# A change to a kernel

A Trainium2 kernel in Tile. Each change is traced through the code before it is run; then its result is given, and at the end why.

## The inputs

From the reference program:

~~~python
D_MODEL = 1024
BATCH = 1
SEQ = 512
DEPTH = 1
HEAD_DIM = 64
N_FOX_HEADS = 8
N_DIL_HEADS = 8
FOX_WIDTH = N_FOX_HEADS * HEAD_DIM
DIL_WIDTH = N_DIL_HEADS * HEAD_DIM
MIX_WIDTH = FOX_WIDTH + DIL_WIDTH
IN_WIDTH = 3 * FOX_WIDTH + N_FOX_HEADS + 3 * DIL_WIDTH
DILATION_PATTERNS = ((128, 1), (512, 4), (2048, 16))
Q_BLOCK = 128
RMS_EPS = 1e-6
NEG_INF = -1e30
PEER_HEADS = 8
PEER_NKEYS = 128
PEER_EXPERTS = PEER_NKEYS * PEER_NKEYS
PEER_TOPK = 16
PEER_QDIM = 256
PEER_HALF = PEER_QDIM // 2
PEER_CHUNK = 128
N_RET_HEADS = 8
RET_HEAD_DIM = D_MODEL // N_RET_HEADS
RET_WIDTH = N_RET_HEADS * RET_HEAD_DIM
RET_CHUNK = 128
ROPE_BASE = 10000.0
CONV_WIDTH = D_MODEL
CONV_GROUPS = 8
CONV_K = 3
FFN_HIDDEN = -(-8 * D_MODEL // (3 * 256)) * 256
EPS = 1e-6
N_MOD = 6
IN_SPLITS = [RET_WIDTH, RET_WIDTH, RET_WIDTH, RET_WIDTH,
             CONV_WIDTH, CONV_WIDTH, CONV_WIDTH,
             D_MODEL, D_MODEL]
IN_COLS = sum(IN_SPLITS)
_drawn_inputs = setup_inputs
def setup_inputs(seed=0):
    out = dict(first_inputs(seed))
    for name, value in second_inputs(seed + 1).items():
        if name != "x":
            out[name + "_2"] = value
    return out
def setup_inputs(seed=0):
    import zlib
    import numpy as np
    out = dict(_drawn_inputs(seed))
    spreads = {}
    factors = {'b_forget': 23.696,
     'ada_b_2': 3.128,
     'norm_mix_g_2': 8.0,
     'ret_w_out_2': 2.751,
     'norm_ffn_g_2': 64.0,
     'final_norm_g_2': 7.828}
    for name, (base, spread) in spreads.items():
        noise = np.random.default_rng([zlib.crc32(name.encode()), seed]).standard_normal(out[name].shape)
        drawn = base * np.exp(spread * noise) if base else spread * noise
        out[name] = __import__('jax').numpy.asarray(drawn.astype(out[name].dtype))
    for name, factor in factors.items():
        out[name] = (out[name] * factor).astype(out[name].dtype)
    return out
~~~

## The kernel

This version passes the check below. Parts that the changes do not touch are left out, as marked.

~~~python
from contextlib import ExitStack, contextmanager
import numpy as np
import concourse.bass as bass
import concourse.tile as tile
from concourse import mybir
from concourse._compat import with_exitstack
F32 = mybir.dt.float32
F32R = mybir.dt.float32r
BF16 = mybir.dt.bfloat16
I32 = mybir.dt.int32
U32 = mybir.dt.uint32
AF = mybir.ActivationFunctionType
OP = mybir.AluOpType
AX = mybir.AxisListType
T = 512
D = 1024
KD = 8
NTB = 4
NH = 8
HD = 64
HB = 22
NEXP = 16384
EPS = 1e-6
NEG = -1e30
LOW = -3.0e38
FP16 = mybir.dt.float16
ND = 3
GT = ND * 128
GSCALE = 2.0 ** 14
LEAD = 34
FAR = 20
NA = 5
LQ = (3,)
LU = (3,)
MT = 3
PACE = 1.0
ME = 8
MG = 1
GB = 8
VT = 3
NROW = 3
CAND = [(a, 16 // (a + 1)) for a in range(16)]
NCAND = sum(n for _, n in CAND)
def f32(ap):
    return ap.bitcast(F32)
def some(ap, s):
    return ap.rearrange("p (b t) -> p b t", t=128)[:, s]
ALL = slice(0, 4)
HALF = (slice(0, 2), slice(2, 4))
TAIL = (slice(0, 4, 3), slice(1, 3))
class Stats:
    def __init__(self, b):
        self.b = b
        self.ps = b.bank("at", "st")
        self.sum = b.tmp.tile([128, T], F32, tag="sum", bufs=1, name="sum")
        self.first = True
    def add(self, k, x, s=ALL):
        b, nc = self.b, self.b.nc
        sq = self.sum if k == 0 else b.tmp.tile([128, T], F32, tag="sq", bufs=2, name="sq")
        nc.scalar.activation(some(sq, s), some(x, s), AF.Square)
        if 0 < k < KD - 1:
            nc.vector.tensor_tensor(some(self.sum, s), some(self.sum, s), some(sq, s), OP.add)
        if k >= KD - 2:
            src = sq if k == KD - 1 else self.sum
            for tb in range(NTB)[s]:
                nc.tensor.matmul(self.ps[:, tb:tb + 1], lhsT=src[:, tb * 128:tb * 128 + 128], rhs=b.mean_w,
                                 start=self.first, stop=k == KD - 1, skip_group_check=True)
                self.first = False
    def mean(self, s=ALL):
        return self.ps[:, s]
class Builder:
    def __init__(self, ctx, tc, a, out):
        self.nc = tc.nc
        self.tc = tc
        self.a = a
        self.out = out
        ep = ctx.enter_context
        self.const = ep(tc.tile_pool(name="const", bufs=1))
        dram = ep(tc.tile_pool(name="dram", bufs=1, space=bass.MemoryType.DRAM))
        self.dr = {"negc": dram.tile([8, T], F32, name="negc_d"),
                   "gates": dram.tile([128, GT // 16, 128, 16], F32, name="gates_d"),
                   "gel": dram.tile([FAR, 128, GT], F32, name="gel_d")}
        self.big = ep(tc.tile_pool(name="big", bufs=1))
        self.w = ep(tc.tile_pool(name="w", bufs=3))
    @contextmanager
    def phase(self, name, slots, t2, banks, small=2):
        self.nt2, self.banks = t2, banks
        with ExitStack() as s:
            if slots:
                self.act = s.enter_context(self.tc.tile_pool(name="act" + name, bufs=slots, reuse_waits="tile"))
            self.tmp = s.enter_context(self.tc.tile_pool(name="tmp" + name, bufs=2, reuse_waits="tile"))
            self.small = s.enter_context(self.tc.tile_pool(name="small" + name, bufs=small, reuse_waits="tile"))
            self.psp = s.enter_context(self.tc.tile_pool(name="ps" + name, bufs=1, space=bass.MemoryType.PSUM, reuse_waits="tile"))
            yield
    def bank(self, tag, name, shape=(128, 512)):
        return self.psp.tile(list(shape), F32, tag=tag, bufs=self.banks[tag], name=name)
    def slot(self, shape, dt, name):
        return self.act.tile(shape, dt, tag="slot", name=name)
    def mm(self, name="mm"):
        return self.bank("mm", name)
    def t2(self, name, dt=F32, shape=(128, 512)):
        return self.tmp.tile(list(shape), dt, tag="t2", bufs=self.nt2, name=name)
    def wload(self, src, shape, low=None, to=None):
        nc = self.nc
        ws = self.w.tile(shape, F32, tag="ws", bufs=4, name="ws")
        nc.sync.dma_start(ws, src)
        wh, wl = to or (self.w.tile(shape, F32R, tag=n, bufs=3, name=n) for n in ("wh", "wl"))
        nc.scalar.activation(wh, ws, AF.Copy)
        (low or nc.vector).tensor_tensor(wl, ws, f32(wh), OP.subtract)
        return wh, wl
    def mm3(self, out, wh, wl, xh, xl, first, last):
        mm = self.nc.tensor.matmul
        mm(out, lhsT=wh, rhs=xh, start=first, stop=False)
        mm(out, lhsT=wh, rhs=xl, start=False, stop=False)
        mm(out, lhsT=wl, rhs=xh, start=False, stop=last)
    def proj_chunk(self, out, src, xh, xl, nk=KD, per=None, low=None):
        per = per or nk
        for k0 in range(0, nk, per):
            n = min(per, nk - k0)
            wh, wl = self.wload(src[:, k0:k0 + n, :], [128, n, 128], low)
            for k in range(n):
                self.mm3(out, wh[:, k], wl[:, k], xh[:, k0 + k], xl[:, k0 + k],
                         k0 + k == 0, k0 + k == nk - 1)
    def proj_nat(self, dst, src, xh, xl, copy, tags, tbs=range(NTB)):
        mm = self.nc.tensor.matmul
        acc = [self.bank(t, "nat") for t in tags]
        for b in range(4):
            wh, wl = self.wload(src[b], [128, 2, 512])
            for tb, o in zip(tbs, acc):
                t = slice(tb * 128, tb * 128 + 128)
                for j in range(2):
                    k = 2 * b + j
                    mm(o, lhsT=xh[:, k, t], rhs=wh[:, j], start=k == 0, stop=False)
                    mm(o, lhsT=xh[:, k, t], rhs=wl[:, j], start=False, stop=False)
                    mm(o, lhsT=xl[:, k, t], rhs=wh[:, j], start=False, stop=k == KD - 1)
            if b < 3:
                yield
        for tb, o in zip(tbs, acc):
            copy(tb, dst[:, tb], o)
        yield
    def split(self, hi, lo, src):
        self.nc.scalar.activation(hi, src, AF.Copy)
        self.nc.vector.tensor_tensor(lo, src, f32(hi), OP.subtract)
    def rsqrt(self, ms, name, eps=EPS):
        nc = self.nc
        v, w, y, t = (self.small.tile(list(ms.shape), F32, name=f"{name}{i}") for i in range(4))
        nc.vector.tensor_scalar(v, ms, float(eps), None, op0=OP.add)
        nc.vector.tensor_scalar(t.bitcast(I32), v.bitcast(I32), 1, None, op0=OP.logical_shift_right)
        nc.vector.tensor_scalar(y.bitcast(I32), t.bitcast(I32), -1.0, float(0x5F3759DF), op0=OP.mult, op1=OP.add)
        nc.vector.tensor_scalar(w, v, -0.5, None, op0=OP.mult)
        for _ in range(3):
            nc.vector.tensor_tensor(t, y, y, OP.mult)
            nc.vector.tensor_tensor(t, t, w, OP.mult)
            nc.vector.scalar_tensor_tensor(y, t, 1.5, y, op0=OP.add, op1=OP.mult)
        return y
    def spread(self, r, p=None):
        n = r.shape[1]
        if p is None:
            p = self.bank("at", "spread", (128, 4, 128))
        for i in range(n):
            self.nc.tensor.transpose(p[:, i], r[:, i:i + 1].to_broadcast([128, 128]), self.ident)
        return p[:, :n]
    def consts(self):
        nc, a, c = self.nc, self.a, self.const
        self.hT = self.big.tile([128, KD, T], F32, name="hT")
        self.xh = self.big.tile([128, KD, T], F32R, name="xh")
        self.xl = self.big.tile([128, KD, T], F32R, name="xl")
        self.xt = self.big.tile([128, D], F32, name="xt")
        self.mean_w = c.tile([128, 1], F32, name="mean_w")
        nc.vector.memset(self.mean_w, 1.0 / D)
        self.vec = c.tile([128, a["vecs"].shape[1]], F32, name="vec")
        nc.scalar.dma_start(self.vec, a["vecs"])
        self.ones1 = c.tile([128, 1], F32, name="ones1")
        nc.vector.memset(self.ones1, 1.0)
        o = self.a["vec_off"]
        self.v = {n: self.vec[:, o[n]:o[n] + w] for n, w in self.a["vec_w"].items()}
    def consts2(self):
        nc, a, c = self.nc, self.a, self.const
        self.ident = c.tile([128, 128], F32, name="ident")
        nc.sync.dma_start(self.ident, a["k_ident"])
        tri = c.tile([128, 128], F32, name="tri")
        nc.sync.dma_start(tri, a["k_tri"])
        self.bf = c.tile([8, 1], F32, name="bf")
        nc.sync.dma_start(self.bf, a["b_forget"])
        self.identb = c.tile([128, 128], BF16, name="identb")
        nc.vector.tensor_copy(self.identb, self.ident)
        self.tri = c.tile([128, 128], BF16, name="trib")
        nc.vector.tensor_copy(self.tri, tri)
    def ada(self, j):
        nc, a = self.nc, self.a
        if j == 0:
            self.cs = self.const.tile([128, KD], F32, name="cs")
            nc.scalar.activation(self.cs, self.v["c"], AF.Silu)
            self.mod = self.const.tile([128, 48], F32, name="mod")
        acc = self.tmp.tile([128, D], F32, tag="fa", bufs=2, name="ada")
        for k in range(KD):
            w = self.w.tile([128, D], F32, tag="ws", bufs=4, name="ws")
            nc.sync.dma_start(w, a["ada_w"][j, k])
            f = self.cs[:, k:k + 1]
            if k == 0:
                nc.scalar.activation(acc, w, AF.Copy, scale=f)
            elif k < NA:
                nc.vector.scalar_tensor_tensor(acc, w, f, acc, op0=OP.mult, op1=OP.add)
            else:
                nc.scalar.activation(w, w, AF.Copy, scale=f)
                nc.gpsimd.tensor_tensor(acc, acc, w, OP.add)
        p = self.bank("pt", "adaps")
        for m in range(8):
            nc.tensor.matmul(p[:, m:m + 1], lhsT=acc[:, m * 128:m * 128 + 128], rhs=self.ones1,
                             start=True, stop=True)
        nc.vector.tensor_tensor(self.mod[:, j * 8:j * 8 + 8], p[:, 0:8],
                                self.v["ada_b"][:, j * 8:j * 8 + 8], OP.add)
        if j == 5:
            self.gs = self.const.tile([128, 16], F32, name="gs")
            for i, (g, sc) in enumerate((("norm_mix_g", 1), ("norm_ffn_g", 4))):
                nc.vector.scalar_tensor_tensor(self.gs[:, i * 8:i * 8 + 8], self.mod[:, sc * 8:sc * 8 + 8], 1.0,
                                               self.v[g], op0=OP.add, op1=OP.mult)
    def norm_split(self, s, g, r, shift=None, each=None, p=None):
        nc = self.nc
        rs = self.spread(r, p)
        for k in range(KD):
            xh, xl = some(self.xh[:, k], s), some(self.xl[:, k], s)
            y = some(self.t2("y"), slice(0, r.shape[1]))
            nc.vector.scalar_tensor_tensor(y, some(self.hT[:, k], s), g[:, k:k + 1], rs, op0=OP.mult, op1=OP.mult)
            if shift is not None:
# ... lines 226 to 232 left out
            if shift is None or k % 2:
                (nc.gpsimd if k % 2 else nc.vector).tensor_tensor(xl, y, f32(xh), OP.subtract)
            if each:
                each(k, y)
    def proj_halves(self, outs, srcs, mid):
        w = [self.wload(i, [128, KD, 128], self.nc.gpsimd) for i in srcs]
        for h in range(2):
            if h:
                mid()
            t = slice(256 * h, 256 * h + 256)
            for o, (wh, wl) in zip(outs, w):
                for k in range(KD):
                    self.mm3(o[:, t], wh[:, k], wl[:, k], self.xh[:, k, t], self.xl[:, k, t], k == 0, k == KD - 1)
    def attention(self):
# ... lines 247 to 252 left out
        r = self.const.tile([128, NTB], F32, name="r1")
# ... lines 254 to 257 left out
        for b in range(4):
# ... lines 259 to 263 left out
            if b == 3:
                self.consts2()
                for k in range(KD):
                    st.add(k, self.hT[:, k])
                nc.vector.tensor_copy(r, self.rsqrt(st.mean(), "n1"))
            next(half[0])
        for _ in range(2):
            next(half[1])
        self.norm_split(ALL, g, r)
        for _ in half[1]:
            pass
        mh = self.slot([128, KD, T], F32R, "mixh")
        ml = self.slot([128, KD, T], F32R, "mixl")
        qk = self.qk(0)
        p = self.mm("fg")
        self.proj_chunk(p, a["w_in_t"][16], xh, xl)
        self.forget(p)
        for c in range(8):
            ahead = self.qk(c + 1) if c < 7 else None
            self.heads(c, *qk, v, mh, ml)
            qk = ahead
            if 1 <= c <= 6:
                self.ada(c - 1)
        self.half1 = self.const.tile([128, 2], F32, name="half1")
        def after(h, st):
            r = self.rsqrt(st.mean(HALF[h]), "n2")
            if h == 0:
                self.norm_split(HALF[0], self.v["norm2_g"], r)
            else:
                nc.vector.tensor_copy(self.half1, r)
        self.resid(a["w_out"], mh, ml, ("mm", "mm"), after)
    def qk(self, c):
        nc, a, xh, xl = self.nc, self.a, self.xh, self.xl
        kind = c // 4
        ks, qh, ql = ([self.tmp.tile([128, T], F32R, tag=f"{n}{i}", name=n) for i in range(2)]
                      for n in ("ks", "qh", "ql"))
        p = self.mm("q")
        self.proj_chunk(p, a["w_in_t"][8 * kind + c % 4], xh, xl)
        for i in range(2):
            u = p[64 * i:64 * i + 64]
            nc.gpsimd.memset(f32(ql[i][64:128]), 0.0)
            nc.scalar.activation(qh[i][0:64], u, AF.Copy, scale=HD ** -0.5)
            nc.scalar.activation(qh[i][64:128], u, AF.Copy, scale=HD ** -0.5)
            nc.vector.scalar_tensor_tensor(ql[i][0:64], u, HD ** -0.5, f32(qh[i][0:64]),
                                           op0=OP.mult, op1=OP.subtract)
        p = self.mm("k")
        self.proj_chunk(p, a["w_in_t"][8 * kind + 4 + c % 4], xh, xl)
        for i in range(2):
            u = p[64 * i:64 * i + 64]
            nc.scalar.activation(ks[i][0:64], u, AF.Copy)
            nc.vector.tensor_tensor(ks[i][64:128], u, f32(ks[i][0:64]), OP.subtract)
        return ks, qh, ql
    def heads(self, c, ks, qh, ql, v, mh, ml):
        nc, a = self.nc, self.a
        fox = c < 4
        den = self.small.tile([128, NTB, 2], F32, name="den")
        o = self.bank("o", "o", (128, NTB, 2, HD))
        bias = []
        for i in range(2):
            h = 2 * (c % 4) + i
            b = self.tmp.tile([128, T], F32, tag="bias", bufs=3, name="bias")
            if fox:
                nc.sync.dma_start(b, self.dr["negc"][h].partition_broadcast(128))
            else:
                nc.sync.dma_start(b, a["k_dil"][:, h])
            bias.append(b)
        for tb in range(NTB):
            n = 128 * (tb + 1)
            w = max(n, 256)
            t = slice(tb * 128, n)
            for i in range(2):
                s = self.bank("at", "s")
                nc.tensor.matmul(s[:, :w], lhsT=qh[i][:, t], rhs=ks[i][:, :w], start=True, stop=False)
                nc.tensor.matmul(s[:, :w], lhsT=ql[i][:, t], rhs=ks[i][:, :w], start=False, stop=not fox)
                if fox:
                    nc.tensor.matmul(s[:, t], lhsT=self.identb, rhs=self.tri, start=False, stop=True)
                b = bias[i][:, :n] if fox else bias[i][:, 512 - n:]
                e = self.tmp.tile([128, T], F32, tag="e", bufs=4, name="e")
                m = self.small.tile([128, 1], F32, tag="m", bufs=4, name="m")
                nc.vector.tensor_tensor_reduce(e[:, :n], s[:, :n], b, scale=-1.0, scalar=3.0e38,
                                               op0=OP.add, op1=OP.min, accum_out=m)
                nc.scalar.activation(e[:, :n], e[:, :n], AF.Exp, bias=m, scale=-1.0, accum_out=den[:, tb, i:i + 1])
                pt = self.bank("pt", "pt", (128, 4, 128))
                for sb in range(tb + 1):
                    nc.tensor.transpose(pt[:, sb], e[:, sb * 128:sb * 128 + 128], self.ident)
                pts = self.tmp.tile([128, 4, 128], F32, tag="pts", bufs=3, name="pts")
                if i:
                    nc.vector.tensor_copy(pts[:, :tb + 1], pt[:, :tb + 1])
                else:
                    nc.scalar.activation(pts[:, :tb + 1], pt[:, :tb + 1], AF.Copy)
                for sb in range(tb + 1):
                    nc.tensor.matmul(o[:, tb, i], lhsT=pts[:, sb],
                                     rhs=v[:, sb, (2 * c + i) * HD:(2 * c + i + 1) * HD],
                                     start=sb == 0, stop=sb == tb)
        rd = self.small.tile([128, NTB, 2], F32, name="rd")
        nc.vector.reciprocal(rd, den)
        mix = self.tmp.tile([128, NTB, 2, HD], F32, tag="mix", bufs=1, name="mix")
        nc.vector.tensor_tensor(mix, o, rd[:, :, :, None].to_broadcast([128, NTB, 2, HD]), OP.mult)
        p = self.bank("pt", "mt")
        for tb in range(NTB):
            nc.tensor.transpose(p[:, tb * 128:tb * 128 + 128], mix[:, tb].rearrange("p i d -> p (i d)"), self.ident)
        self.split(mh[:, c], ml[:, c], p)
    def resid(self, w, xh, xl, tags, after, gate=None):
        nc = self.nc
        st = Stats(self)
        def add(m, p, t, s):
            h = self.hT[:, m, t]
            if gate is None:
                nc.vector.tensor_tensor(h, p[:, t], h, OP.add)
            else:
                nc.vector.scalar_tensor_tensor(h, p[:, t], gate[:, m:m + 1], h, op0=OP.mult, op1=OP.add)
            st.add(m, self.hT[:, m], s)
        n = KD - len(tags)
        for m in range(n):
            p = self.mm("res")
            self.proj_chunk(p, w[m], xh, xl)
            add(m, p, slice(0, T), ALL)
        keep = self.slot([128, KD - n, 2, KD, 128], F32R, "wlast")
        ws = [self.wload(w[m], [128, KD, 128], to=(keep[:, m - n, 0], keep[:, m - n, 1])) for m in range(n, KD)]
        ps = [self.bank(t, "res") for t in tags]
        for h in range(2):
            t = slice(256 * h, 256 * h + 256)
            for m in range(n, KD):
                p, (wh, wl) = ps[m - n], ws[m - n]
                for k in range(KD):
                    self.mm3(p[:, t], wh[:, k], wl[:, k], xh[:, k, t], xl[:, k, t], k == 0, k == KD - 1)
                add(m, p, t, HALF[h])
            after(h, st)
    def forget(self, p):
        nc = self.nc
        f1, f2 = (self.tmp.tile([8, 2, T], F32, tag="fa", bufs=2, name="fg") for _ in range(2))
        z, m, e, u = f1[:, 0], f1[:, 1], f2[:, 0], f2[:, 1]
        nc.vector.tensor_scalar(z, p[0:8], self.bf, None, op0=OP.add)
        nc.vector.scalar_tensor_tensor(m, z, -1.0, z, op0=OP.mult, op1=OP.min)
        nc.scalar.activation(e, m, AF.Exp)
        nc.vector.tensor_scalar(u, e, 1.0, None, op0=OP.add)
        nc.vector.tensor_scalar(m, u, 1.0, None, op0=OP.subtract)
        nc.vector.tensor_tensor(e, e, m, OP.subtract)
        nc.vector.reciprocal(m, u)
        nc.vector.tensor_tensor(e, e, m, OP.mult)
        nc.scalar.activation(m, u, AF.Ln)
        nc.vector.tensor_tensor(e, e, m, OP.add)
        nc.vector.scalar_tensor_tensor(e, z, 0.0, e, op0=OP.min, op1=OP.subtract)
        nc.vector.memset(z, 1.0)
        nc.vector.tensor_tensor_scan(u, z, e, 0.0, op0=OP.mult, op1=OP.add)
        nc.vector.tensor_scalar(z, u, -1.0, None, op0=OP.mult)
        nc.scalar.dma_start(self.dr["negc"], z)
    def queries(self):
        nc, a = self.nc, self.a
        xh, xl = self.xh, self.xl
        xp = {}
        def xt(k, y):
            if k % 4 == 0:
                xp[0] = self.bank("at", "xt")
            nc.tensor.transpose(xp[0][:, k % 4 * 128:k % 4 * 128 + 128], y[:, 1], self.ident)
            if k % 4 == 3:
                nc.scalar.activation(self.xt[:, k // 4 * 512:k // 4 * 512 + 512], xp[0], AF.Copy)
        self.ef = self.big2.tile([128, NTB, 8, 16], F32, name="ef")
        self.g = self.big2.tile([128, NTB, 8, 16], F32, name="g")
        pend = None
        for c in range(16):
            if c % 4 == 0:
                tv = self.small.tile([128, 4, NTB, 16], F32, name="tv")
                ti = self.small.tile([128, 4, NTB, 16], U32, name="ti")
            if c == 0:
                ps = [self.mm("q") for _ in range(3)]
                self.proj_halves(ps, [a["wq"][i] for i in range(3)],
                                 lambda: self.norm_split(HALF[1], self.v["norm2_g"], self.half1, each=xt))
            if c < 3:
                p = ps[c]
            else:
                p = self.mm("q")
                self.proj_chunk(p, a["wq"][c], xh, xl, low=nc.vector if c % 4 in LQ else nc.gpsimd)
            q = self.t2("qc")
            nc.scalar.activation(q, p, AF.Copy)
            sk = self.tmp.tile([128, 128], F32, tag="sk", bufs=3, name="sk")
            nc.sync.dma_start(sk, a["subkeys"][c])
            s = self.bank("at", "sp", (128, 4, 128))
            for tb in range(NTB):
                nc.tensor.matmul(s[:, tb], lhsT=q[:, tb * 128:tb * 128 + 128], rhs=sk,
                                 start=True, stop=True)
            sc = self.tmp.tile([128, 4, 128], F32, tag="sc", bufs=3, name="sc")
            nc.scalar.activation(sc, s, AF.Copy)
            for tb in range(NTB):
                self.top16(sc[:, tb], tv[:, c % 4, tb], ti[:, c % 4, tb])
            self.more(nc.vector if c % 4 in LU else nc.gpsimd)
            if pend is not None:
                next(pend, None)
            if c % 4 == 3:
                pend = self.level2(c // 4, tv, ti)
        for _ in pend:
            for _ in range(MT):
                self.more(nc.gpsimd)
    def level2(self, grp, tv, ti):
        nc = self.nc
        tf = self.small.tile([128, 4, NTB, 16], F32, name="tf")
        nc.scalar.activation(tf, ti, AF.Copy)
        v = tv.rearrange("p (h q) t k -> p h q t k", q=2)
        x = tf.rearrange("p (h q) t k -> p h q t k", q=2)
        x1 = self.small.tile([128, 2, NTB, 16], F32, name="x1")
        nc.scalar.activation(x1, x[:, :, 0], AF.Copy, scale=128.0)
        cand = self.small.tile([128, 2, NTB, NCAND], F32, name="cand")
        cidx = self.small.tile([128, 2, NTB, NCAND], F32, name="cidx")
        o = 0
        for i, n in CAND:
            sh = [128, 2, NTB, n]
            nc.vector.tensor_tensor(cand[:, :, :, o:o + n], v[:, :, 1, :, 0:n],
                                    v[:, :, 0, :, i:i + 1].to_broadcast(sh), OP.add)
            nc.gpsimd.tensor_tensor(cidx[:, :, :, o:o + n], x[:, :, 1, :, 0:n],
                                    x1[:, :, :, i:i + 1].to_broadcast(sh), OP.add)
            o += n
        yield
        cv = self.small.tile([128, 2, NTB, 16], F32, name="cv")
        ci = self.small.tile([128, 2, NTB, 16], U32, name="ci")
        cf = self.small.tile([128, 2, NTB, 16], FP16, name="cf")
        for h in range(2):
            for tb in range(NTB):
                self.top16(cand[:, h, tb], cv[:, h, tb], ci[:, h, tb])
            nc.scalar.activation(cf[:, h], ci[:, h], AF.Copy)
        e = self.small.tile([128, 2, NTB, 16], F32, name="ex")
        nc.vector.tensor_tensor(e, cv, cv[:, :, :, 0:1].to_broadcast([128, 2, NTB, 16]), OP.subtract)
        nc.scalar.activation(e, e, AF.Exp)
        yield
        for h in range(2):
            for tb in range(NTB):
                oh = self.tmp.tile([128, NCAND, 16], FP16, tag="oh", bufs=3, name="oh")
                nc.vector.tensor_tensor(oh, self.iotac, cf[:, h, tb, None, :].to_broadcast([128, NCAND, 16]),
                                        OP.is_equal)
                ov = self.tmp.tile([128, NCAND, 16], F32, tag="ov", bufs=2, name="ov")
                (nc.vector if grp == 3 and tb % 2 else nc.gpsimd).tensor_tensor(ov, oh, cidx[:, h, tb, :, None].to_broadcast([128, NCAND, 16]), OP.mult)
                nc.vector.tensor_reduce(self.ef[:, tb, 2 * grp + h], ov.rearrange("p c k -> p k c"),
                                        axis=AX.X, op=OP.add)
            if h == 0:
                yield
        z = self.small.tile([128, 2, NTB], F32, name="z")
        nc.vector.tensor_reduce(z, e, axis=AX.X, op=OP.add)
        nc.vector.reciprocal(z, z)
        nc.vector.tensor_tensor(self.g[:, :, 2 * grp:2 * grp + 2].rearrange("p t h k -> p h t k"), e,
                                z[:, :, :, None].to_broadcast([128, 2, NTB, 16]), OP.mult)
    def top16(self, s, v, i):
        nc = self.nc
        n = s.shape[-1]
        nc.vector.max(v[:, 0:8], s)
        nc.vector.max_index(i[:, 0:8], v[:, 0:8], s)
        r = self.small.tile([128, 128], F32, tag="rest", bufs=2, name="rest")
        nc.vector.match_replace(r[:, :n], v[:, 0:8], s, LOW)
        nc.vector.max(v[:, 8:16], r[:, :n])
        nc.vector.max_index(i[:, 8:16], v[:, 8:16], r[:, :n])
    def gates(self):
        nc = self.nc
        eu = self.small.tile([128, NTB, 128], U32, bufs=1, name="eu")
        nc.vector.tensor_copy(eu, self.ef.rearrange("p t h k -> p t (h k)"))
        self.eidx = self.big2.tile([128, 128], U32, name="eidx")
        nc.vector.tensor_copy(self.eidx, eu[:, NTB - 1])
        self.gt = self.big2.tile([128, 128], F32, name="gt")
        nc.vector.tensor_copy(self.gt, self.g[:, NTB - 1].rearrange("p h k -> p (h k)"))
        iu = self.small.tile([128, 2, ND, 128], U32, bufs=1, name="iu")
        nc.vector.tensor_scalar(iu[:, 0], eu[:, :ND], 7, None, op0=OP.logical_shift_right)
        nc.vector.tensor_scalar(iu[:, 1], eu[:, :ND], 127, None, op0=OP.bitwise_and)
        iff = self.small.tile([128, 2, ND, 128], F32, bufs=1, name="iff")
        nc.vector.tensor_copy(iff, iu)
        iT = [self.small.tile([128, GT], FP16, bufs=1, name=f"iT{j}") for j in range(2)]
        gT = [self.small.tile([128, GT], FP16, bufs=1, name=f"gT{j}") for j in range(2)]
        for j in range(3):
            p = self.bank("at", "it")
            for tb in range(ND):
                src = iff[:, j, tb] if j < 2 else self.g[:, tb].rearrange("p h k -> p (h k)")
                nc.tensor.transpose(p[:, tb * 128:tb * 128 + 128], src, self.ident)
            if j < 2:
                nc.scalar.activation(iT[j], p[:, :GT], AF.Copy)
            else:
                nc.scalar.activation(gT[0], p[:, :GT], AF.Copy, scale=GSCALE)
                nc.vector.scalar_tensor_tensor(gT[1], p[:, :GT], GSCALE, gT[0], op0=OP.mult, op1=OP.subtract)
        for c in range(GT // 16):
            gs = self.tmp.tile([128, 128, 16], F32, tag="gs", bufs=2, name="gst")
            for q in range(2):
                t0 = 16 * c + 8 * q
                o = [self.tmp.tile([128, 128, 8], FP16, tag=f"o{j}", name=f"o{j}") for j in range(4)]
                def bc(x):
                    return x[:, None, t0:t0 + 8].to_broadcast([128, 128, 8])
                nc.vector.tensor_tensor(o[0], self.iota8, bc(iT[0]), OP.is_equal)
                nc.vector.tensor_tensor(o[1], self.iota8, bc(iT[1]), OP.is_equal)
                nc.vector.tensor_tensor(o[2], o[1], bc(gT[0]), OP.mult)
                nc.gpsimd.tensor_tensor(o[3], o[1], bc(gT[1]), OP.mult)
                for w in range(2):
                    p = self.bank("g", "gp", (128, 4, 128))
                    for t in range(4):
                        i = 4 * w + t
                        nc.tensor.matmul(p[:, t], lhsT=o[0][:, :, i], rhs=o[2][:, :, i], start=True, stop=False)
                        nc.tensor.matmul(p[:, t], lhsT=o[0][:, :, i], rhs=o[3][:, :, i], start=False, stop=True)
                    nc.scalar.activation(gs[:, :, 8 * q + 4 * w:8 * q + 4 * w + 4],
                                         p.rearrange("p t i -> p i t"), AF.Copy, scale=1.0 / GSCALE)
            nc.sync.dma_start(self.gd[:, c], gs)
            if c % MG == 0:
                self.more()
    def more(self, low=None):
        i = self.un
        if i - FAR >= min(128, self.vn + LEAD):
            return
        self.un += 1
        j = i - FAR if i >= FAR else 128 - FAR + i
        h = self.gel.tile([128, GT], F32, tag="gel", bufs=LEAD, name="gel")
        if i < 128:
            self.upart(j, h, low)
        if i < FAR:
            self.nc.sync.dma_start(self.dr["gel"][i], h)
            return
        if i >= 128:
            self.nc.sync.dma_start(h, self.dr["gel"][i - 128])
        self.hid[j] = h
    def upart(self, j, h, low):
        nc = self.nc
        wh, wl = self.wload(self.a["u_blk"][j], [128, KD, 128], low)
        p = self.pu.tile([128, GT], F32, tag="u", bufs=2, name="up")
        for k in range(KD):
            self.mm3(p, wh[:, k], wl[:, k], self.xh[:, k, :GT], self.xl[:, k, :GT], k == 0, k == KD - 1)
        nc.scalar.activation(h, p, AF.Gelu)
    def vprep(self, j, low):
        nc = self.nc
        if j % GB == 0:
            self.gr = self.tmp.tile([128, GT // 16, GB, 16], F32, tag="gr", bufs=2, name="gr")
            nc.sync.dma_start(self.gr, self.gd[:, :, j:j + GB, :])
        w = self.hid.pop(j)
        wv = w.rearrange("p (c t) -> p c t", t=16)
        nc.vector.tensor_tensor(wv, wv, self.gr[:, :, j % GB], OP.mult)
        ah = self.tmp.tile([128, GT], F32R, tag="ah", bufs=VT, name="ah")
        al = self.tmp.tile([128, GT], F32R, tag="al", bufs=VT, name="al")
        self.split(ah, al, w)
        vh, vl = self.wload(self.a["v_blk"][j], [128, D], low)
        return j, ah, al, vh, vl
    def vmul(self, tb, q, j, ah, al, vh, vl):
        mm = self.nc.tensor.matmul
        t = slice(tb * 128, tb * 128 + 128)
        d = slice(q * 512, q * 512 + 512)
        o = self.oacc[2 * tb + q]
        mm(o, lhsT=ah[:, t], rhs=vh[:, d], start=j == 0, stop=False)
        mm(o, lhsT=ah[:, t], rhs=vl[:, d], start=False, stop=False)
        mm(o, lhsT=al[:, t], rhs=vh[:, d], start=False, stop=j == 127)
    def row(self, table, j):
        u = self.tmp.tile([128, D], F32, tag="row", bufs=NROW, name="row")
        self.nc.gpsimd.indirect_dma_start(out=u, out_offset=None, in_=self.a[table],
                                          in_offset=bass.IndirectOffsetOnAxis(ap=self.eidx[:, j:j + 1], axis=0))
        return u
    def gather_step(self, i):
        nc = self.nc
        if i == 0:
            self.hg = self.small.tile([128, 128], F32, bufs=1, name="hg")
            self.wg = self.small.tile([128, 128], F32, bufs=1, name="wg")
            self.acc = self.tmp.tile([128, D], F32, tag="acc", bufs=1, name="acc")
        if i < 128:
            u = self.row("peer_u", i)
            scr = self.tmp.tile([128, D], BF16, tag="scr", bufs=1, name="scr")
            nc.vector.tensor_tensor_reduce(scr, u, self.xt, scale=1.0, scalar=0.0,
                                           op0=OP.mult, op1=OP.add, accum_out=self.hg[:, i:i + 1])
            return
        j = i - 128
        if j == 0:
            nc.scalar.activation(self.wg, self.hg, AF.Gelu)
            nc.vector.tensor_tensor(self.wg, self.wg, self.gt, OP.mult)
        u = self.row("peer_v", j)
        if j == 0:
            nc.vector.tensor_scalar(self.acc, u, self.wg[:, 0:1], None, op0=OP.mult)
        else:
            nc.vector.scalar_tensor_tensor(self.acc, u, self.wg[:, j:j + 1], self.acc, op0=OP.mult, op1=OP.add)
    def back(self, tb, q, src):
        nc = self.nc
        p = self.pu.tile([128, 4, 128], F32, tag="u", bufs=2, name="bk")
        for j in range(4):
            nc.tensor.transpose(p[:, j], src[:, j * 128:j * 128 + 128], self.ident)
        h = self.hT[:, 4 * q:4 * q + 4, tb * 128:tb * 128 + 128]
        nc.vector.tensor_tensor(h, p, h, OP.add)
        sq = self.tmp.tile([128, 4, 128], F32, tag="row", bufs=NROW, name="sqt")
        nc.scalar.activation(sq, h, AF.Square)
        for j in range(4):
            k = 4 * q + j
            nc.tensor.matmul(self.st4[:, tb], lhsT=sq[:, j], rhs=self.gw[:, k], start=k == 0, stop=k == 7)
    def between(self, s, p):
        nc = self.nc
        v = self.small.tile([128, 2, 2], F32, name="v4")
        nc.vector.tensor_scalar(v[:, 0], self.st4[:, s, 0], EPS, None, op0=OP.add)
        nc.vector.scalar_tensor_tensor(v[:, 1], v[:, 0], EPS, self.st4[:, s, 1], op0=OP.mult, op1=OP.add)
        r = self.rsqrt(v, "n3", 0.0)
        nc.vector.tensor_copy(self.r1[:, s], r[:, 0])
        if p is None:
            nc.vector.tensor_copy(self.half1, r[:, 1])
        else:
            self.norm_split(s, self.gg, r[:, 1], self.mod[:, 0:8], p=p)
    def peer(self):
        nc, tc = self.nc, self.tc
        self.hid = {}
        self.un = self.vn = 0
        with ExitStack() as s:
            self.gd = self.dr["gates"]
            self.big2 = s.enter_context(tc.tile_pool(name="big2", bufs=1, reuse_waits="tile"))
            self.gel = s.enter_context(tc.tile_pool(name="gel", bufs=1, reuse_waits="tile"))
            self.pu = s.enter_context(tc.tile_pool(name="pu", bufs=1, space=bass.MemoryType.PSUM, reuse_waits="tile"))
            with self.phase("q", 0, 4, {"mm": 3, "at": 3}):
                self.iotac = self.small.tile([128, NCAND, 16], FP16, bufs=1, name="iotac")
                nc.gpsimd.iota(self.iotac, pattern=[[1, NCAND], [0, 16]], base=0, channel_multiplier=0,
                               allow_small_or_imprecise_dtypes=True)
                self.queries()
            with self.phase("g", 0, 1, {"at": 2, "g": 4}):
                self.iota8 = self.small.tile([128, 128, 8], FP16, bufs=1, name="iota8")
                nc.gpsimd.iota(self.iota8, pattern=[[1, 128], [0, 8]], base=0, channel_multiplier=0,
                               allow_small_or_imprecise_dtypes=True)
                self.gates()
            with self.phase("e", 0, 2, {"acc": 6}):
                self.oacc = [self.bank("acc", f"oacc{i}") for i in range(6)]
                last = []
                for _ in range(ME):
                    self.more(nc.gpsimd)
                done, spent, total = 0, 0, 256 - self.un
                with tc.manual_schedule(engines={mybir.EngineType.Pool}):
                    for j in range(128):
                        ahead = min(128, self.un)
                        self.more(nc.gpsimd)
                        ahead = min(128, self.un) - ahead
                        x = self.vprep(j, None if ahead else nc.gpsimd)
                        if j < 128 - VT:
                            for i in range(6):
                                self.vmul(i // 2, i % 2, *x)
                        else:
                            last.append(x)
                        self.vn = j + 1
                        spent += 1 + ahead
                        while done < (256 if j == 127 else min(256, 256 * PACE * spent / total)):
                            self.gather_step(done)
                            done += 1
                self.gw = self.small.tile([128, KD, 2], F32, bufs=1, name="gw")
# ... lines 693 to 696 left out
                self.gg = self.const.tile([128, KD], F32, name="gg")
                nc.vector.tensor_tensor(self.gg, gf, self.gs[:, 0:8], OP.mult)
                self.r1 = self.const.tile([128, NTB], F32, name="rn")
                for tb in range(ND):
                    for q in range(2):
                        for x in last:
                            self.vmul(tb, q, *x)
                        o = self.tmp.tile([128, 512], F32, tag="row", bufs=NROW, name="oev")
# ... lines 705 to 729 left out
        for dst, turn, add in ((self.sin, 0.0, 0.0), (self.cos, 0.25, np.pi / 2)):
# ... lines 731 to 789 left out
        def after(h, st):
            r = self.rsqrt(st.mean(HALF[h]), "n4")
            if h == 0:
                self.norm_split(HALF[0], self.gs[:, 8:16], r, self.mod[:, 24:32])
            else:
                nc.vector.tensor_copy(self.half1, r)
# ... lines 796 to 821 left out
        def add(m, p, t, s):
            h = self.hT[:, m, t]
            nc.vector.scalar_tensor_tensor(h, p[:, t], self.mod[:, 40 + m:41 + m], h, op0=OP.mult, op1=OP.add)
            st.add(m, self.hT[:, m], s)
# ... lines 826 to 851 left out
    def ret_head(self, h, xh, xl, v, zh, zl):
        nc, a = self.nc, self.a
        qk = []
        for sec in range(2):
# ... lines 856 to 860 left out
            q = self.tmp.tile([128, T], F32, tag="rq", bufs=3, name="rq")
# ... lines 862 to 865 left out
        dec = self.tmp.tile([128, T], F32, tag="dec", name="dec")
        nc.sync.dma_start(dec, a["k_decay"][h])
        sc = self.tmp.tile([128, 1280], F32, tag="rsc", bufs=1, name="rsc")
# ... lines 869 to 880 left out
        st = self.small.tile([128, 4, 6], F32, name="st")
        mv = self.small.tile([128, 4, 2], F32, name="mv")
# ... lines 883 to 899 left out
    def conv_chunk(self, m, xh, xl, ch, cl):
# ... lines 901 to 907 left out
        u = self.tmp.tile([128, T + 2], F32, tag="u", name="uu")
# ... lines 909 to 921 left out
def body(ctx, tc, a, out):
    b = Builder(ctx, tc, a, out)
    b.consts()
    with b.phase("a", 3, 2, {"at": 2, "mm": 2, "o": 2, "pt": 2}):
        b.attention()
    b.peer()
    with b.phase("s", 5, 3, {"at": 2, "pt": 1, "o": 1, "mm": 4}):
        b.mixer()
    with b.phase("f", 6, 5, {"at": 2, "mm": 4}):
        b.ffn()
def cols(w):
    k, n = w.shape
    return np.ascontiguousarray(w.reshape(k // 128, 128, n // 128, 128).transpose(2, 1, 0, 3))
def rows(w):
    n = w.shape[1]
    return np.ascontiguousarray(w.reshape(4, 2, 128, n // 512, 512).transpose(3, 0, 2, 1, 4))
def part(v):
    return np.ascontiguousarray(v.reshape(-1, 128).T)
def layout(x):
# ... lines 941 to 944 left out
    t = [w[:, 0:1024], w[:, 1544:2568], w[:, 1536:1664]]
    f["w_in_t"] = cols(np.concatenate(t, axis=1))
    f["w_in_v"] = rows(np.concatenate([w[:, 1024:1536], w[:, 2568:3080]], axis=1))
    f["b_forget"] = np.ascontiguousarray(i["b_forget"].reshape(8, 1))
    f["w_out"] = cols(i["w_out"][0])
# ... lines 950 to 967 left out
    vec = {"norm1_g": part(i["norm1_g"]), "norm2_g": part(i["norm2_g"]), "normf_g": part(i["normf_g"]),
# ... lines 969 to 971 left out
           "inv_freq": np.concatenate([inv, inv]).astype(np.float32).reshape(128, 1)}
    f["vecs"] = np.ascontiguousarray(np.concatenate(list(vec.values()), axis=1))
    p = np.arange(128)
    f["k_ident"] = np.eye(128, dtype=np.float32)
    f["k_tri"] = np.where(p[None, :] <= p[:, None], 0.0, NEG).astype(np.float32)
    d = p[:, None] - np.arange(T)[None, :] + 384
    mult = ((d >= 0) & (d <= 128)).astype(np.int64) + ((d >= 0) & (d % 4 == 0)) + ((d >= 0) & (d % 16 == 0))
# ... lines 979 to 992 left out
def kernel(**inputs):
# ... lines 994 to 999 left out
    for n, v in arrays.items():
        feed[f"in_{n}"] = v
        a[n] = nc.dram_tensor(f"in_{n}", v.shape, mybir.dt.from_np(v.dtype), kind="ExternalInput").ap()
    out = nc.dram_tensor("out_0", (128, KD, T), F32, kind="ExternalOutput").ap()
# ... lines 1004 to 1009 left out
~~~

## The check

Each version is built for the chip and then run in the instruction-level simulator with its race detector on. The run must end, and the outputs must be finite and agree with the reference within bounds. A version can fail by a data race, a semaphore race, a deadlock, NaN or inf, wrong values, a read of memory that it has not written, or a refusal by the build. The simulator fills memory that was never written with NaN and refuses most reads of bytes that still belong to an earlier tile. Tile gives a tile its slot at its first write; tiles of one tag take their slots in the order in which the code first writes them, while other ready work may be reordered; a deadlock over slots is found when the kernel is built.

## Change 1, to the kernel above

~~~diff
--- before.py
+++ after.py
@@ -31,7 +31,7 @@
 FAR = 20
 NA = 5
 LQ = (3,)
-LU = (3,)
+LU = (2,)
 MT = 3
 PACE = 1.0
 ME = 8
@@ -451,6 +451,14 @@
                 next(pend, None)
             if c % 4 == 3:
                 pend = self.level2(c // 4, tv, ti)
+        next(pend)
+        nc.scalar.activation(self.g, self.g, AF.Exp)
+        z = self.small.tile([128, NTB, 8], F32, name="z")
+        nc.vector.tensor_reduce(z, self.g, axis=AX.X, op=OP.add)
+        nc.vector.reciprocal(z, z)
+        nc.vector.tensor_tensor(self.g, self.g, z[:, :, :, None].to_broadcast([128, NTB, 8, 16]), OP.mult)
+        for _ in range(MT):
+            self.more(nc.gpsimd)
         for _ in pend:
             for _ in range(MT):
                 self.more(nc.gpsimd)
@@ -480,9 +488,8 @@
             for tb in range(NTB):
                 self.top16(cand[:, h, tb], cv[:, h, tb], ci[:, h, tb])
             nc.scalar.activation(cf[:, h], ci[:, h], AF.Copy)
-        e = self.small.tile([128, 2, NTB, 16], F32, name="ex")
+        e = self.g[:, :, 2 * grp:2 * grp + 2].rearrange("p t h k -> p h t k")
         nc.vector.tensor_tensor(e, cv, cv[:, :, :, 0:1].to_broadcast([128, 2, NTB, 16]), OP.subtract)
-        nc.scalar.activation(e, e, AF.Exp)
         yield
         for h in range(2):
             for tb in range(NTB):
@@ -495,11 +502,6 @@
                                         axis=AX.X, op=OP.add)
             if h == 0:
                 yield
-        z = self.small.tile([128, 2, NTB], F32, name="z")
-        nc.vector.tensor_reduce(z, e, axis=AX.X, op=OP.add)
-        nc.vector.reciprocal(z, z)
-        nc.vector.tensor_tensor(self.g[:, :, 2 * grp:2 * grp + 2].rearrange("p t h k -> p h t k"), e,
-                                z[:, :, :, None].to_broadcast([128, 2, NTB, 16]), OP.mult)
     def top16(self, s, v, i):
         nc = self.nc
         n = s.shape[-1]
~~~

### Trace

1. The hunks in order.
   - `LU = (2,)` instead of `(3,)`: moves which `c` gives `nc.vector` rather than `nc.gpsimd` to `self.more`, hence to the `wl` subtraction in `wload`.
   - `queries`, after the `c` loop: `next(pend)`, then an in-place Exp of all of `self.g`, a new `z` tile [128, 4, 8] from `small`, a reduce, a reciprocal, a broadcast multiply into `self.g`, and `MT` calls of `more`.
   - `level2`: `e` is no longer a `small` tile "ex" but a rearranged view of `self.g[:, :, 2*grp:2*grp+2]`; the Exp is gone.
   - `level2` tail: the per-group `z`, reduce, reciprocal and multiply are gone.

2. The `LU` hunk. `upart(j, h, low)` passes `low` to `wload`, which runs `(low or nc.vector).tensor_tensor(wl, ws, f32(wh), OP.subtract)`. Both engines read and write SBUF only here: `ws`, `wh` and `wl` come from `self.w`. Trips with `c % 4 == 2` (c = 2, 6, 10, 14) now use Vector, and c = 3, 7, 11, 15 use GpSimd. The order of first writes to `ws`, `wh`, `wl` is that of the code and does not change. Nothing is wrong here.

3. How often `more` is called. Formerly `for _ in pend` met three yields of group 3, so 3 × 3 = 9 calls. Now `next(pend)` consumes the first yield and is followed by `for _ in range(MT)`, 3 calls; the remaining loop meets two yields, 6 calls. The total is again 9, and with the 16 calls in the loop 25 as before. `self.un` enters the next phase unchanged, so the `gel` slots and the `FAR` spill keep their counts.

4. The new `z`. Its shape is [128, 4, 8], 128 bytes per partition, as was [128, 2, 4]; it takes default tag "z" in `small`. The "ex" tile of 512 bytes disappears, so space only shrinks. `self.g` is [128, 4, 8, 16]; `tensor_reduce` over X leaves [128, 4, 8]; the broadcast `z[:, :, :, None]` to [128, 4, 8, 16] matches. Exp on ScalarE and the Vector operations are all on SBUF fp32. The operands are legal.

5. The view `e`. `self.g[:, :, 2*grp:2*grp+2].rearrange("p t h k -> p h t k")` is [128, 2, 4, 16], matching `cv` [128, 2, NTB, 16] and the broadcast of `cv[:, :, :, 0:1]`. Partition dim 0 is untouched. The same view was the destination of the removed multiply, so the write is a plain strided SBUF write. For group 0 it covers heads 0–1, group 1 heads 2–3, group 2 heads 4–5, group 3 heads 6–7.

6. Who writes each part of `self.g`, and when. The generator has these segments:
   - segment 1, up to the first `yield`: `tf`, `x1`, `cand`, `cidx`;
   - segment 2, up to the second `yield`: `top16` of `cand` into `cv`, `ci`, then `cf`, then `nc.vector.tensor_tensor(e, cv, ...)`;
   - segment 3: one-hot for h = 0, then `yield`;
   - segment 4: one-hot for h = 1, end.

   Group 0: `pend = self.level2(0, ...)` is set at the end of trip c = 3, where nothing runs since it is a generator. `next(pend, None)` runs segment 1 at c = 4, segment 2 at c = 5 (writes heads 0–1), segment 3 at c = 6, segment 4 at c = 7. Then `pend` becomes group 1.

   Group 1: segments at c = 8, 9, 10, 11; heads 2–3 are written at c = 9. Group 2: segments at c = 12, 13, 14, 15; heads 4–5 are written at c = 13.

   Group 3: at c = 15 the `next(pend, None)` comes before `if c % 4 == 3`, so it finishes group 2; only then is `pend = self.level2(3, tv, ti)`. When the loop ends, group 3 has run no segment at all.

7. Does the single `next(pend)` bring heads 6–7 into existence before the Exp? It runs segment 1 only, which stops at the `yield` after the `CAND` loop. The line that writes `e` for group 3 is in segment 2, after that yield. So the next traced line, `nc.scalar.activation(self.g, self.g, AF.Exp)`, reads [128, 4, 8, 16] of which heads 6–7, `self.g[:, :, 6:8]`, have no earlier write. Search for another writer: `self.g` is created in `queries`, has no memset, and in the printed code only `e` and the new lines write it. The one removed writer, the multiply at the end of `level2`, also came late. Dependencies are recorded in trace order, so the later write cannot be pulled ahead to feed this read; it is ordered behind it as a write after a read.

8. What those bytes hold. `big2` is opened in `peer`, after phase "a" has closed `acta`, `tmpa` and `smalla`. The `act` pool there has three slots of 8 × 512 × 4 = 16384 bytes, which held attention tensors. The exact address of `big2` is the allocator's choice, but either the bytes belonged to an earlier tile, whose read is refused, or they were never written and hold NaN. In both cases heads 6–7 of `g` are read with no write in this tile.

9. What would follow if the read went through. Reduce and multiply run per head, so heads 0–5 come out as correct softmax weights. Then `for _ in pend` runs segment 2 of group 3, which overwrites heads 6–7 with `cv - cv[..., 0]`. No Exp and no normalisation comes after it. The first weight would be 0 and the others at most 0, so `gates` would take raw differences as gate weights: finite and wrong. This is a second consequence, met later.

10. The remaining places. The removed `small` tiles carried waits only for their own slots and data. `gates` reads `self.g` after `queries` in trace order, and Tile orders that. `self.ef` is written as before in segments 3 and 4. No wait used elsewhere is lost.

11. Weighing. The read in step 7 occurs on every schedule, since it follows from generator order, not timing, and it comes before the wrong weights of step 9. The forecast is a refused read of heads 6–7 of `self.g`, unwritten when the Exp runs; NaN or wrong values are the lesser possibilities if the checker labels it otherwise.

Verdict before the run: it reads memory that it has not written, or goes out of bounds (chance of passing: 2 in 100).

### Result

The version read memory that it had not written, or went out of bounds.

~~~text
RuntimeError: Attempt to read data for sbuf tensor g_2954 (id: 508) accessed memory that's potentially conflicting with
  - mixh_467 (line 98, id: 66)
~~~

## Trying a fix

Steps 7 and 8 found this fault: `g_2954` is `self.g`, whose heads 6–7 the new Exp reads unwritten, over bytes still counted as `mixh_467`, one of the attention slots. The repair must run segment 2 of group 3 before the Exp, which also cures step 9.

~~~diff
--- before.py
+++ after.py
@@ -452,4 +452,7 @@
             if c % 4 == 3:
                 pend = self.level2(c // 4, tv, ti)
+        next(pend)
+        for _ in range(MT):
+            self.more(nc.gpsimd)
         next(pend)
         nc.scalar.activation(self.g, self.g, AF.Exp)
~~~

The second `next(pend)` writes heads 6–7, so the Exp finds all eight heads written, and nothing overwrites them afterwards. The loop over `pend` then meets one yield, so the calls of `more` stay 3 + 3 + 3 = 9. The `small` tiles keep their order and space, apart from the dropped "ex" and the earlier, single `z`. The remaining risk is a slot or scheduling effect of `LU` or of the earlier first write of `g`; it looks small. Chance of passing: 93 in 100.

The patched version passed the check.

The pass confirms that a second segment of group 3 traced before the Exp removes the refused read; the version was not run on a chip. This cures the fault and keeps the whole-tile Exp and the `LU` hunk, which no run tested alone. The forecast's "nothing overwrites them afterwards" is false: the new in-place multiply writes all of `self.g` after the Exp. What holds is that no raw difference is written over them.

## Why change 1 failed

The rule, from the code: a generator runs only up to its next `yield`, so a write that lies beyond it is not traced yet and cannot feed a read traced before it. That such a read is refused comes from the check. Before the change the Exp worked per group, on a private `e`, right after its write. A chip would be harmed too: `gates` would use raw differences as weights for group 3 (not run).

The trace in hindsight. The forecast was right; step 7 decided it, with the generator order of step 6. Step 4 is false in "128 bytes per partition, as was [128, 2, 4]": the old `z` is 2 × 4 × 4 = 32 bytes, the new one 4 × 8 × 4 = 128. Its conclusion that space shrinks stands, since the 512-byte "ex" tile goes. Step 8 left open whether the bytes were an earlier tile's or never written; the message settles it for the former. The wrong weights of step 9 are absent from the patched version, where the raw differences of heads 6 and 7 are written before the Exp and not again after it.

To carry over. When per-group work in a generator is merged into one whole-tile operation outside it, count the yields and confirm that the last group's write has been run before that operation is traced.
